# A change to a kernel

A Trainium2 kernel in raw Bass. Each change is traced through the code before it is run; then its result is given, and at the end why.

## The inputs

From the reference program:

~~~python
D_MODEL = 1024
BATCH = 1
SEQ = 256
DEPTH = 2
DEC_BATCH = 1
DEC_SEQ = 1024
PAST_LEN = 256
GRID_W = 64
N_HEADS = 16
HEAD_DIM = D_MODEL // N_HEADS
WIN_H = 8
WIN_W = 16
Q_BW = WIN_W
KEY_BW = 2 * WIN_W
CTX_QBLOCK = 128
D_FF = ((8 * D_MODEL // 3 + 255) // 256) * 256
N_BANDS = 16
PE_DIM = 1 + 2 * N_BANDS
FILT_W = 64
MOD_SHIFT = 0.05
DECAY_MIN = math.log(1e2) / 1.5
DECAY_MAX = math.log(1e2) / 0.3
N_HY = (DEPTH + 1) // 2
N_NA = DEPTH // 2
ALPHA = (2 * DEPTH) ** 0.25
BETA = (8 * DEPTH) ** -0.25
LN_EPS = 1e-5
kernel_name = "hyena_natten_deepnorm_dit_step"
_drawn_inputs = setup_inputs
def setup_inputs(seed: int = 0) -> dict:
    key = jax.random.key(seed)
    ks = iter(jax.random.split(key, 40))
    f32 = jnp.float32
    def nrm(shape, scale):
        return jax.random.normal(next(ks), shape, f32) * scale
    D = D_MODEL
    return {
        "x_prompt": nrm((BATCH, SEQ, D), 1.0),
        "x_sample": nrm((DEC_BATCH, DEC_SEQ, D), 1.0),
        "cache_k": nrm((DEC_BATCH, N_NA, N_HEADS, PAST_LEN, HEAD_DIM), 1.0),
        "cache_v": nrm((DEC_BATCH, N_NA, N_HEADS, PAST_LEN, HEAD_DIM), 1.0),
        "c": nrm((DEC_BATCH, D), 1.0),
        "c_ctx": nrm((D,), 1.0),
        "ada_w": nrm((DEPTH, D, 6 * D), 0.5 * D ** -0.5),
        "ada_b": nrm((DEPTH, 6 * D), 0.02),
        "ln1_g": 1.0 + nrm((DEPTH, D), 0.02),
        "ln1_b": nrm((DEPTH, D), 0.02),
        "ln2_g": 1.0 + nrm((DEPTH, D), 0.02),
        "ln2_b": nrm((DEPTH, D), 0.02),
        "ffn_w_in": nrm((DEPTH, D, 2 * D_FF), D ** -0.5),
        "ffn_w_out": nrm((DEPTH, D_FF, D), BETA * D_FF ** -0.5),
        "hy_w_in": nrm((N_HY, D, 3 * D), D ** -0.5),
        "hy_sconv_w": nrm((N_HY, 3, 3 * D), 3 ** -0.5),
        "hy_sconv_b": nrm((N_HY, 3 * D), 0.02),
        "hy_pe_w1": nrm((N_HY, PE_DIM, FILT_W), PE_DIM ** -0.5),
        "hy_pe_b1": nrm((N_HY, FILT_W), 0.02),
        "hy_pe_w2": nrm((N_HY, FILT_W, FILT_W), FILT_W ** -0.5),
        "hy_pe_b2": nrm((N_HY, FILT_W), 0.02),
        "hy_pe_w3": nrm((N_HY, FILT_W, 2 * D), FILT_W ** -0.5),
        "hy_sin_freq": 1.0 + nrm((N_HY, 2, FILT_W), 0.1),
        "hy_decay": jax.random.uniform(next(ks), (N_HY, 2 * D), f32, DECAY_MIN, DECAY_MAX),
        "hy_bias": nrm((N_HY, D), 1.0),
        "hy_w_out": nrm((N_HY, D, D), BETA * D ** -0.5),
        "na_w_qkv": nrm((N_NA, D, 3 * D), D ** -0.5),
        "na_rpb": nrm((N_NA, N_HEADS, 2 * WIN_H - 1, 2 * WIN_W - 1), 0.1),
        "na_w_out": nrm((N_NA, D, D), BETA * D ** -0.5),
    }
def setup_inputs(seed=0):
    import zlib
    import numpy as np
    out = dict(_drawn_inputs(seed))
    spreads = {}
    factors = {'cache_k': 8.0, 'cache_v': 7.547, 'na_rpb': 64.0}
    for name, (base, spread) in spreads.items():
        noise = np.random.default_rng([zlib.crc32(name.encode()), seed]).standard_normal(out[name].shape)
        drawn = base * np.exp(spread * noise) if base else spread * noise
        out[name] = __import__('jax').numpy.asarray(drawn.astype(out[name].dtype))
    for name, factor in factors.items():
        out[name] = (out[name] * factor).astype(out[name].dtype)
    return out
~~~

## The kernel

This version passes the check below. Parts that the changes do not touch are left out, as marked.

~~~python
import concourse.bass as bass
from concourse import mybir
from collections import namedtuple
from contextlib import ExitStack
import math
import numpy as np
F32 = mybir.dt.float32
F32R = mybir.dt.float32r
BF16 = mybir.dt.bfloat16
ALU = mybir.AluOpType
ACT = mybir.ActivationFunctionType
AX = mybir.AxisListType
D = 1024
KT = D // 128
LS, LP = 1024, 256
TOK = LS + LP
# ... lines 17 to 35 left out
def hyena_natten_step(nc, t):
    ctx = ExitStack()
    with ctx:
        names = [0]
        def sb(name, shape, dt=F32, where=ctx):
            names[0] += 1
            return where.enter_context(nc.sbuf_tensor(f"{name}_{names[0]}", shape, dt))
        def sem(name, where=ctx):
            names[0] += 1
            if where is ctx:
                return ctx.enter_context(nc.semaphore(f"{name}_{names[0]}"))
# ... lines 47 to 93 left out
        def load_entry(sp, c, src, i=None, n=0, width=1024):
# ... lines 95 to 97 left out
        def split_hi(act, c, i=None, n=0, width=1024, used=None):
# ... lines 99 to 104 left out
            act.activation(wh[:, s, 0:width], raw[:, s, 0:width], ACT.Copy).then_inc(w_hi, 1)
# ... lines 106 to 141 left out
        banks = psum.enter_context(nc.psum_tensor("ps_front", [128, 4096], F32))
        with stage() as st:
# ... lines 144 to 183 left out
            pg, pta = [banks[:, 1536 * g:1536 * g + 1536] for g in range(2)], banks[:, 3072:4096]
            pt, pa = pta[:, 0:512], pta[:, 512:1024]
            pe_ad = pg[1][:, 1024:1024 + 2 * E_PE]
# ... lines 187 to 211 left out
            ps_mlp = (pg[0], pta)
            ROWS = {10 * q + j + 2: 6 * q + j for q in range(3) for j in range(2 * (16 - E_PE) // 3)}
            LAST_ROW = max(ROWS)
            def bank(s):
                return pg[0][:, s % 3 * 512:s % 3 * 512 + 512]
            def gbank(g):
                return pg[1][:, g % 2 * 512:g % 2 * 512 + 512]
# ... lines 219 to 229 left out
            def pin(j):
                return pg[(j + 1) % 2]
# ... lines 232 to 388 left out
            def _(act):
                def basis_hi(j):
                    act.wait_ge(bs_in[j], 16)
                    act.activation(basis_part(j, 0)[:, 0:basis_width(j)], basis_raw(j), ACT.Copy).then_inc(bs_hi, 1)
# ... lines 393 to 396 left out
                def w3_high(q):
# ... lines 398 to 400 left out
                    act.activation(w3h[q % 2], w3[:, q % 2, :, :], ACT.Copy).then_inc(w3_hi, 1)
# ... lines 402 to 406 left out
                def pq_high(g):
# ... lines 408 to 412 left out
                    act.activation(pq_h[g // 10 % 2][:, g % 10, :, :], pq[:, g % 2, :, :], ACT.Copy).then_inc(ph_ok, 1)
                def odd_half(s):
# ... lines 415 to 417 left out
                    act.activation(odd[s % 2], bank(s)[:, 256:512], ACT.Copy).then_inc(odd_ok, 1)
                def x_high(k):
# ... lines 420 to 424 left out
                    for p, (p0, p1) in enumerate(PARTS):
                        ins = act.activation(xk(k, 0)[:, p0:p1], xr[k // 4][:, k % 4, 1, p0:p1], ACT.Identity,
                                             scale=aff[:, 0, k, p:p + 1], bias=aff[:, 1, k, p:p + 1])
                    ins.then_inc(xh_ok, 1)
                def sine(layer, h):
# ... lines 430 to 433 left out
                    else:
                        act.activation(hd2[:, c0:c1], arg[:, c0:c1], ACT.Sin, scale=-TURN).then_inc(sin_ok, 1)
                        act.wait_ge(sin_ok, 2 * layer + h + 1)
                        act.activation(hs[:, c0:c1], hd2[:, c0:c1], ACT.Copy).then_inc(hs_hi, 1)
# ... lines 438 to 480 left out
                def high(i, cc, r):
                    b0, b1, src = TR[r]
                    act.wait_ge(tr, 1 + i * 6 + (3 * cc + r + 1))
                    act.activation(t_h[:, b0:b1, slice(i * 256 + 128 * cc, i * 256 + 128 * cc + 128)],
                                   src[:, 0:128 * (b1 - b0)].rearrange("p (b c) -> p b c", c=128),
                                   ACT.Copy).then_inc(th_ok, 1)
                for i in range(4):
                    for cc in range(2):
                        for role in range(3):
# ... lines 490 to 510 left out
                            act.activation(dst[:, :], pin(j)[:, 0:TOK], ACT.Identity,
                                           scale=tile[:, 0, 1:2], bias=tile[:, 0, 3:4]).then_inc(z_ok, 1)
# ... lines 513 to 665 left out
            def _(pe):
# ... lines 667 to 699 left out
                def transform(s):
# ... lines 701 to 707 left out
                    ntaps, first = (4, (0, 4)) if j < 8 else (1, (8, 9))
                    wh_j, wl_j = basis_part(j, 0), basis_part(j, 1)
                    ph, pl = pq_h[q % 2], pq_l[q % 2]
                    for side in range(2):
                        for k in range(ntaps):
                            blk = (side * ntaps + k) * 128
                            for term, (w, x) in enumerate(((wh_j, ph), (wh_j, pl), (wl_j, ph))):
                                last = pe.matmul(bank(s)[:, 256 * side:256 * side + 256], w[:, blk:blk + 128],
                                                 x[:, first[side] + k, j % 2, :], start=k == 0 and term == 0,
# ... lines 717 to 780 left out
        with stage() as st:
# ... lines 782 to 809 left out
            b_in, bh_ok, bl_ok, sx_in, an_ok, yp_ok, ya, yb2, g_ok, ah_ok, al_ok = [
                sem(n, st) for n in ("b_in", "bh_ok", "bl_ok", "sx_in", "an_ok", "yp_ok", "ya", "yb", "g_ok", "ah_ok", "al_ok")]
# ... lines 812 to 817 left out
            def high_two(act, j):
                c = e0 + 2 + j
                act.wait_ge(w_loaded[c % 2], 16 * (c // 2) + 16)
                act.activation(x2_h[:, j, :], raw[:, c % 2, :], ACT.Copy).then_inc(w_hi, 1)
# ... lines 822 to 828 left out
            def _(sp):
# ... lines 830 to 837 left out
                def load_inverse(n):
# ... lines 839 to 841 left out
                    sp.dma_start(ist[:, :], src).then_inc(b_in, 16)
# ... lines 843 to 900 left out
            def _(act):
                def ctx_high(n):
                    act.wait_ge(y_ok, 18 + 2 * (n // 2))
                    act.activation(yc_h[:, n, :], yc[:, n, :], ACT.Copy).then_inc(ch_ok, 1)
# ... lines 905 to 908 left out
                def inverse_high(f):
                    act.wait_ge(b_in, 16 * f + 16)
                    act.activation(piece(ib_h, f), raw_piece(), ACT.Copy).then_inc(bh_ok, 1)
                for f in range(8):
                    load_spectrum(f, 0)
                    load_spectrum(f, 1)
                    if f == 0:
                        act.activation(gate[:, :], pf[1][:, 0:TOK], ACT.Identity, scale=conv_p[:, 23, 1:2],
                                       bias=conv_p[:, 23, 3:4]).then_inc(z_ok, 1)
# ... lines 918 to 929 left out
                for j in range(2):
                    act.wait_ge(y67_in, 32)
                    act.activation(wh[:, (e0 + j) % 2, 768:1024], y67[:, j, :], ACT.Copy).then_inc(h67_ok, 1)
# ... lines 933 to 936 left out
                for c in range(8):
# ... lines 938 to 942 left out
                    act.activation(an[:, :], pi[c % 2][1], ACT.Copy).then_inc(an_ok, 1)
# ... lines 944 to 951 left out
                    act.activation(yt[:, LS:TOK], pc[:, 256 * c:256 * c + 256], ACT.Copy).then_inc(yp_ok, 1)
# ... lines 953 to 955 left out
                    act.activation(a_h[:, c, :], yt[:, :], ACT.Copy).then_inc(ah_ok, 1)
# ... lines 957 to 1018 left out
            def _(pe):
                for f in range(9):
# ... lines 1021 to 1025 left out
                    if f < 8:
                        for pm in range(2):
                            first = 4 * ((pm + f) % 2)
                            last = products(pe, ef0 + f, [
                                (4 * pm + k, t_h[:, first + k, :], t_l[:, first + k, :],
# ... lines 1031 to 1083 left out
                            pe.wait_ge(cl_ok, 4)
                            for n in range(8):
                                last = context(n)
                            last.then_inc(c_mm, 1)
        psum.close()
        e0 += E_INV
        wsh = E_INV
        NORM = namedtuple("NORM", "units ends prod acc sq s2_ok s1_ok stat cst sd rc dg bc xc xn hi xm_ok lo")
        ORDER = (2, 0, 1)
        shared = []
        def first_att(place):
            return (place("q_hl0", 92672, [128, 2, TOK], F32R), place("k_hl0", 70144, [128, 1536], F32R),
                    place("mask", 65536, [128, 6, 384], BF16),
                    nc.alloc_sbuf_tensor_at(names_of("rpb_t"), [128, 2, 16, RPB_W], F32, offset=base_w).ap())
        def names_of(name):
            names[0] += 1
            return f"{name}_{names[0]}"
        def load_qk(sp, q, k, pair, hh, q_done, k_done):
            rows = slice(64 * hh, 64 * hh + 64)
            for hl in range(2):
                for half in range(2):
                    sp.dma_start(q[64 * half:64 * half + 64, hl, :].bitcast(F32), q_d[hl, pair, rows, :]).then_inc(q_done, 16)
            for hl in range(2):
                sp.dma_start(k[64 * hl:64 * hl + 64, :].bitcast(F32), k_d[hl, pair, rows, :]).then_inc(k_done, 16)
        def load_bias(sp, bias, pair, hh, done):
            for r in range(8):
                table = t["rpb"][pair * 2 + hh, :]
                src = bass.AP(table.tensor, table.offset + ((r + 1) * RPB_W - 15), [[1, 16], [1, 16 * RPB_W]])
                sp.dma_start(bias[16 * r:16 * r + 16, hh, :, :].rearrange("p a b -> p (a b)"), src).then_inc(done, 16)
        def qkv_parts(st, e0, place, pg, px, n2, y_out):
            vwh, vwl = [place(n, 32768 * b, [128, KT, D], F32R) for b, n in enumerate(("vw_hi", "vw_lo"))]
            zf = place("z_f32", 65536, [128, 2, TOK])
# ... lines 1116 to 1122 stand in the diff
                sem(n, st) for n in ("ch_ok", "cl_ok", "c_out", "zf_ok", "zh_ok", "zl_ok", "v_mm", "vh_ok", "vl_ok", "vf_ok")]
            q_e, k_e, b_e, ms_in, ms_ok = [sem(n, st) for n in ("q_e", "k_e", "b_e", "ms_in", "ms_ok")]
            EV = e0 + 16
            VM = (8, 9, 0, 1, 2, 3, 4, 5, 6, 7)
            att = first_att(place)
            shared.append(att)
            m_raw = nc.alloc_sbuf_tensor_at("mask_raw", [128, 768], F32, offset=base_w + 4096).ap()
            def qkv_sp_in(sp):
                def cache_in(n):
                    if n < 2:
                        src = t["cache_kt"][8 * n:8 * n + 8, :, :].rearrange("(a h) d k -> (h d) a k", h=2)
                        dst = zf[:, n, 0:1024].rearrange("p (a k) -> p a k", k=256)
                    else:
                        src = t["cache_v"][4 * n - 8:4 * n - 4, :, :, :].rearrange("a k b d -> k a (b d)")
                        dst = zc[:, n - 2, 0:1024].rearrange("p (a k) -> p a k", k=256)
                    sp.dma_start(dst, src).then_inc(c_in[n], 16)
                sp.wait_ge(n2.acc, 24)
                for n in range(4):
                    cache_in(n)
                load_entry(sp, e0 + 2, wsrc(e0 + 2 - wsh))
            def qkv_sp(sp):
                def cache_out(n):
                    for hl, x in enumerate((vwh, vwl)):
                        if n < 2:
                            sp.dma_start(k_d[hl, 4 * n:4 * n + 4, :, TOK:1536].rearrange("a p k -> p a k"),
                                         x[:, n, :].bitcast(F32).rearrange("p (a k) -> p a k", k=256)).then_inc(c_out, 16)
                        else:
                            for blk in range(2):
                                sp.dma_start(vc_d[4 * n - 8:4 * n - 4, :, blk, hl, :].rearrange("a k d -> k a d"),
                                             x[:, n, :].bitcast(F32).rearrange("p (a b d) -> p a b d", a=4, b=2)[:, :, blk, :]
                                             ).then_inc(c_out, 16)
                for n in range(4):
# ... lines 1155 to 1158 left out
                def tile(i, j, kind):
# ... lines 1160 to 1164 left out
                        else:
                            sp.dma_start(k_d[hl, i * 2 + j, :, 0:TOK], x[:, j, :].bitcast(F32)).then_inc(z_out[j], 16)
                    if kind:
                        sp.dma_start(t["nk"][i * 2 + j, :, :], zf[:, j, LS:TOK]).then_inc(z_out[j], 16)
                with sp.Fori(0, 4) as i:
                    for j in range(2):
                        load_entry(sp, e0 + 4 + j, wsrc(i * 2 + (e0 + 4 + j - wsh)), i, 2)
                        tile(i, j, 0)
                with sp.Fori(0, 3) as i:
                    for j in range(2):
                        load_entry(sp, e0 + 12 + j, wsrc(i * 2 + (e0 + 12 + j - wsh)), i, 2)
                        tile(i, j, 1)
                for c in range(EV + 2, EV + 10):
                    load_entry(sp, c, wsrc(c - wsh))
                tile(3, 0, 1)
                tile(3, 1, 1)
                q0, k0, mask, bias = att
                for n, m in enumerate(VM):
                    sp.wait_ge(vl_ok, 2 * n + 2)
                    sp.dma_start(v_d[128 * m:128 * m + 128, :, :, :], zv[n % 2].bitcast(F32)).then_inc(v_out[n % 2], 16)
                    if n < 2:
                        sp.wait_ge(vf_ok, 2 * n + 2)
                        sp.dma_start(t["nv"][128 * m - LS:128 * m - LS + 128, :], zf[:, n, 0:1024]).then_inc(c_out, 16)
                    if n == 2:
                        for j in range(2):
                            sp.wait_ge(z_out[j], 1 + 32 * 4 + 48 * 4)
                        sp.wait_ge(c_out, 16 * 14)
                        load_qk(sp, q0, k0, 0, 0, q_e, k_e)
                        sp.wait_ge(w_split, EV + 10)
                        load_bias(sp, bias, 0, 0, b_e)
                    if 3 <= n < 6:
                        if n > 3:
# ... lines 1197 to 1205 stand in the diff
                def cache_lo(n):
                    pool.wait_ge(ch_ok, n + 1)
                    pool.tensor_tensor(vwl[:, n, :], (zf, zc)[n // 2][:, n % 2, 0:1024], vwh[:, n, :].bitcast(F32),
                                       ALU.subtract).then_inc(cl_ok, 1)
                cache_lo(0)
                split_lo(pool, e0 + 2)
                cache_lo(1)
                cache_lo(2)
                split_lo(pool, e0 + 3)
                cache_lo(3)
                with pool.Fori(0, 6) as i:
                    for j in range(2):
                        split_lo(pool, e0 + 4 + j, i, 2)
                for k in range(KT):
                    pool.wait_ge(w_hi, EV + k + 1)
                    pool.tensor_tensor(vwl[:, k, :], raw[:, (EV + k) % 2, :], vwh[:, k, :].bitcast(F32),
                                       ALU.subtract).then_inc(w_split, 1)
                for j in range(2):
                    split_lo(pool, EV + 8 + j)
            def qkv_act(act):
                act.sem_inc(z_out[0], 1)
                act.sem_inc(z_out[1], 1)
                act.wait_ge(y_out, 16 * 24)
                for n in range(4):
                    act.wait_ge(c_in[n], 16)
                    act.activation(vwh[:, n, :], (zf, zc)[n // 2][:, n % 2, 0:1024], ACT.Copy).then_inc(ch_ok, 1)
                def tile(i, j, kind):
                    n = 8 * kind + j
                    act.wait_ge(w_used, i * 2 + (e0 + n + 1))
                    if kind == 0:
                        act.wait_ge(cl_ok, 1 + j)
                        act.wait_ge(z_out[j], i * 32 + 1)
                    else:
                        act.wait_ge(z_out[j], i * 48 + 129)
                    act.activation(zf[:, j, :], pg[j][:, 0:TOK], ACT.Copy,
                                   scale=1.0 if kind else -HD ** -0.5).then_inc(zf_ok, 1)
                    act.wait_ge(zf_ok, i * 2 + (n + 1))
                    if kind == 0:
                        act.activation(blocked(zh[:, j, 0:LS]), zf[:, j, 0:LS].rearrange("p (r j c) -> p r j c", j=4, c=16),
                                       ACT.Copy)
                        act.activation(zh[:, j, LS:TOK], zf[:, j, LS:TOK], ACT.Copy).then_inc(zh_ok, 1)
                    else:
                        act.activation(zh[:, j, :], zf[:, j, :], ACT.Copy).then_inc(zh_ok, 1)
                with act.Fori(0, 4) as i:
                    for j in range(2):
                        split_hi(act, e0 + 2 + j, i, 2)
                        tile(i, j, 0)
                with act.Fori(0, 3) as i:
                    for j in range(2):
                        split_hi(act, e0 + 10 + j, i, 2)
                        tile(i, j, 1)
                act.wait_ge(c_out, 16 * 12)
                for k in range(KT):
                    c = EV + k
                    act.wait_ge(w_loaded[c % 2], 16 * (c // 2) + 16)
                    act.activation(vwh[:, k, :], raw[:, c % 2, :], ACT.Copy).then_inc(w_hi, 1)
                tile(3, 0, 1)
                tile(3, 1, 1)
                for n in range(20):
# ... lines 1265 to 1272 stand in the diff
                    act.wait_ge(v_mm, n + 1)
                    if n == 0:
                        act.wait_ge(z_out[0], 1 + 32 * 4 + 48 * 4)
                        act.wait_ge(z_out[1], 1 + 32 * 4 + 48 * 4)
# ... lines 1277 to 1285 stand in the diff
                    dve.wait_ge(zh_ok, i * 2 + (n + 1))
                    if kind == 0:
                        dve.wait_ge(cl_ok, 3 + j)
                        dve.tensor_tensor(blocked(zl[:, j, 0:LS]), zf[:, j, 0:LS].rearrange("p (r j c) -> p r j c", j=4, c=16),
                                          blocked(zh[:, j, 0:LS].bitcast(F32)), ALU.subtract)
                        dve.tensor_tensor(zl[:, j, LS:TOK], zf[:, j, LS:TOK], zh[:, j, LS:TOK].bitcast(F32),
                                          ALU.subtract).then_inc(zl_ok, 1)
                    else:
                        dve.tensor_tensor(zl[:, j, :], zf[:, j, :], zh[:, j, :].bitcast(F32),
                                          ALU.subtract).then_inc(zl_ok, 1)
                for kind in range(2):
                    with dve.Fori(0, 4) as i:
                        for j in range(2):
                            tile(i, j, kind)
                for n in range(20):
                    m, h = n // 2, n % 2
                    dve.wait_ge(vh_ok, n + 1)
                    if n == 0:
                        dve.wait_ge(z_out[0], 1 + 32 * 4 + 48 * 4)
# ... lines 1305 to 1311 stand in the diff
                if j == 0:
                    pe.wait_ge(n2.acc, 23 + ci)
                else:
                    pe.wait_ge(n2.acc, 24)
                    pe.wait_ge(n2.s2_ok, 21)
                for k in ks:
                    pe.wait_ge(n2.lo, 8 * ci + k + 1)
                    products(pe, e0 + j, [(k, a_h[:, k, :], a_l[:, k, :], pg[j])], (CHUNKS[ORDER[ci]],),
                             k == 0, k == KT - 1)
            def qkv_pe(pe):
                for j in range(2):
                    for k in range(KT):
                        pe.wait_ge(n2.lo, 16 + k + 1)
                        last = products(pe, e0 + j, [(k, a_h[:, k, :], a_l[:, k, :], pg[j])], (CHUNKS[ORDER[2]],),
                                        k == 0, k == KT - 1)
                    last.then_inc(w_used, 1)
                with pe.Fori(0, 7) as i:
                    for j in range(2):
                        pe.wait_ge(w_split, i * 2 + (e0 + j + 3))
                        pe.wait_ge(zf_ok, i * 2 + (j + 1))
                        products(pe, e0 + j, [(k, a_h[:, k, :], a_l[:, k, :], pg[j]) for k in range(KT)],
# ... lines 1333 to 1341 stand in the diff
                            pe.wait_ge(w_split, EV + k + 1)
# ... lines 1343 to 1349 stand in the diff
        def stage_rest(layer, e0):
            ef = e0 + E_OUT
            eq = ef + E_FFN
            last_layer = layer == 1
            with stage() as st:
                order2 = ORDER
                base = nc.sbuf_base
                sb("arena", [128, 25728], F32, st)
                def place(name, at_byte, shape, dt=F32):
                    return nc.alloc_sbuf_tensor_at(f"{name}_l{layer}", shape, dt, offset=base + at_byte).ap()
                xt = place("x_t", 0, [128, KT, TOK])
                s1 = place("sum_x", 40960, [128, TOK])
                s2 = place("sum_xx", 46080, [128, TOK])
                cb = place("silu_c", 40960, [128, 2, 1024])
                sg = place("hid", 51200, [128, TOK])
                aw = place("ada_w", 56320, [128, 1024])
                hh = place("hid_hi", 60416, [128, 2, 2, TOK], F32R)
                hl = place("hid_lo", 80896, [128, 2, 2, TOK], F32R)
                aw2 = place("ada_w2", 60416, [128, 1024])
                cb0 = place("silu_c0", 80896, [128, 2, 1024])
                diag = place("diag", 78848, [128, 4, 128])
                xm = place("xm2", 95232, [128, 2, 512])
                xm_e = place("xm_end", 51200, [128, 2, 512])
                a_f = nc.alloc_sbuf_tensor_at(f"a_hi_f32_l{layer}", [128, KT, TOK], F32, offset=base_a).ap()
                tail = CHUNKS[order2[2]][0]
                diag_e = a_f[:, 0:4, 768:896]
                cm = place("st_in", 101376, [128, 16])
                cv = place("st_var", 101440, [128, 8])
                cd = place("st_sd", 101472, [128, 8])
                cr = place("st_r", 101504, [128, 8])
                acc_a = place("ada_acc", 101536, [128, 10, 2])
                pg = [st.enter_context(nc.psum_tensor(f"ps_r{layer}{g}", [128, 1536], F32)) for g in range(2)]
                px = st.enter_context(nc.psum_tensor(f"ps_x{layer}", [128, 1024], F32))
# ... lines 1383 to 1396 left out
                if not last_layer:
                    qkv_sp_in, qkv_sp, qkv_pool, qkv_act, qkv_dve, qkv_first, qkv_pe = qkv_parts(st, eq, place, pg, px, n2, y_out)
# ... lines 1399 to 1408 left out
                def bank(n, w):
                    return pg[n % 4 // 3][:, n % 4 % 3 * 512:n % 4 % 3 * 512 + w]
                sq = pg[1][:, 512:1536].rearrange("p (n c) -> p n c", c=512)
# ... lines 1412 to 1487 left out
                def _(pe):
                    def stat(ln, ci):
# ... lines 1490 to 1497 left out
                        small = pg[1] if last else px
# ... lines 1499 to 1507 left out
                    def means(ln, ci):
# ... lines 1509 to 1511 left out
                        pe.matmul(px[:, 0:c1 - c0], meanw[:, :], s1[:, c0:c1], start=True, stop=True).then_inc(ln.stat, 1)
                    def spread(ln, ci):
# ... lines 1514 to 1516 left out
                        pe.matmul(px[:, 512:512 + w].rearrange("p (a b) -> p a b", b=128), meanw[:, :], d,
# ... lines 1518 to 1539 left out
                    def first(j, ci, ks=range(KT)):
                        pe.wait_ge(w_split, ef + j + 1)
                        for k in ks:
                            pe.wait_ge(n1.lo, 8 * ci + k + 1)
                            last = products(pe, ef + j, [(k, a_h[:, k, :], a_l[:, k, :], pg[j])], (CHUNKS[ORDER[ci]],),
# ... lines 1545 to 1547 left out
                    def step_in(i, e, r):
                        if r is None:
                            pe.wait_ge(n1.acc, 23)
                            first(0, 0)
                            pe.wait_ge(n1.acc, 24)
                            first(0, 1, range(3))
                            stat(n1, 2)
                            first(1, 0)
                            first(0, 1, range(3, 5))
                            means(n1, 2)
                            spread(n1, 2)
                            first(0, 1, range(5, 8))
                            first(1, 1)
                            first(0, 2)
                            first(1, 2)
                        for j in range(2 if r is None else 0, 4):
# ... lines 1564 to 1569 left out
                            products(pe, e + j, [(k, a_h[:, k, :], a_l[:, k, :], pg[j % 2]) for k in range(KT)],
                                     CHUNKS).then_inc(w_used, 1)
                    def step_out(i, e, r):
                        pe.wait_ge(hl_ok, at(2 * i + 2, r, 4))
                        for m in range(8):
# ... lines 1575 to 1580 left out
                            last = products(pe, e + m // 4, [(2 * (m % 4) + k, hh[:, i % 2, k, :], hl[:, i % 2, k, :],
                                                              pg[m % 2]) for k in range(2)], CHUNKS)
                            last.then_inc(w_used if m % 4 == 3 else out_mm, 1)
                    rounds(step_in, step_out, False)
                    def end_pair(i, m, ci):
# ... lines 1586 to 1598 left out
                        for k in range(2):
# ... lines 1600 to 1604 left out
                            for term, (w, x) in enumerate(((w_h, hh), (w_h, hl), (w_l, hh))):
# ... lines 1606 to 1644 left out
                def _(act):
# ... lines 1646 to 1654 left out
                    def root(ln, ci):
                        w = width(ln, ci) // 64
                        act.wait_ge(ln.cst, 4 * ci + 4)
                        act.activation(cd[:, 0:w], cv[:, 0:w], ACT.Sqrt, bias=eps[:, :]).then_inc(ln.sd, 1)
                    def modulate(ln, ci, ks):
                        c0, c1 = CHUNKS[chunk(ln, ci)]
                        p = int(c0 >= LS)
                        for k in ks:
                            q = 8 * ci + k
                            act.wait_ge(ln.xn, q + 1)
                            act.activation(a_h[:, k, c0:c1], xt[:, k, c0:c1], ACT.Identity,
                                           scale=aff[:, 0, k, p:p + 1], bias=aff[:, 1, k, p:p + 1]).then_inc(ln.hi, 1)
                            if q >= 2:
                                act.wait_ge(ln.lo, q - 1)
                            act.activation((xm if ln is n1 else xm_e)[:, q % 2, 0:c1 - c0], xt[:, k, c0:c1], ACT.Identity,
                                           scale=aff[:, 0, k, p:p + 1], bias=aff[:, 1, k, p:p + 1]).then_inc(ln.xm_ok, 1)
                    def final(ci, ks):
                        c0, c1 = CHUNKS[order2[ci]]
                        for k in ks:
                            act.wait_ge(n2.xn, 8 * ci + k + 1)
                            act.activation(xt[:, k, c0:c1], xt[:, k, c0:c1], ACT.Identity, scale=ln_p[:, 4 * layer + 2, k:k + 1],
                                           bias=ln_p[:, 4 * layer + 3, k:k + 1]).then_inc(xa_ok, 1)
                    for k in range(KT):
                        act.wait_ge(x_in[k], 16)
                        if layer == 0:
                            act.activation(xt[:, k, :], xt[:, k, :], ACT.Copy, scale=ALPHA).then_inc(xs_ok, 1)
                        else:
                            act.activation(xt[:, k, :], xt[:, k, :], ACT.Identity, scale=axs[:, 0, k:k + 1],
                                           bias=axs[:, 1, k:k + 1]).then_inc(xs_ok, 1)
# ... lines 1684 to 1711 left out
                    def end_high(j):
# ... lines 1713 to 1715 left out
                        act.activation(end_slot(a_h, j), end_raw(c), ACT.Copy).then_inc(w_hi, 1)
                    def step_in(i, e, r):
                        for k in range(2):
# ... lines 1719 to 1721 left out
                            act.activation(sg[:, :], pg[0][:, 0:TOK], ACT.Silu).then_inc(silu, 1)
# ... lines 1723 to 1727 left out
                            act.activation(hh[:, i % 2, k, :], sg[:, :], ACT.Copy).then_inc(hh_ok, 1)
# ... lines 1729 to 1732 left out
                            if r is None:
                                for n in range(4 * k, 4 * k + 4):
                                    act.activation(xt[:, n, :], xt[:, n, :], ACT.Identity, scale=axs[:, 0, n:n + 1],
                                                   bias=axs[:, 1, n:n + 1]).then_inc(xa_ok, 1)
# ... lines 1737 to 1767 left out
                def _(pool):
# ... lines 1769 to 1806 left out
                    def step_in(i, e, r):
                        for k in range(2):
                            split_lo(pool, e + 2 + 2 * k, r, 12)
                            if r == 4 and i == 2 and k == 1:
# ... lines 1811 to 1813 left out
                                pool.tensor_tensor(hl[:, 0, k, c0:c1], sg[:, c0:c1], hh[:, 0, k, c0:c1].bitcast(F32),
                                                   ALU.subtract).then_inc(hl_e, 1)
                                pool.tensor_tensor(hl[:, 0, k, 0:LS], sg[:, 0:LS], hh[:, 0, k, 0:LS].bitcast(F32),
# ... lines 1817 to 1823 left out
                            pool.tensor_tensor(hl[:, i % 2, k, :], sg[:, :], hh[:, i % 2, k, :].bitcast(F32),
# ... lines 1825 to 1844 left out
                def _(dve):
# ... lines 1846 to 1866 left out
                    def variance(ln, ci):
# ... lines 1868 to 1872 left out
                        small = pg[1] if ci == 2 else px
# ... lines 1874 to 1891 left out
                    def normalise(ln, ci, k0):
# ... lines 1893 to 1895 left out
                        for k in (k0, k0 + 1):
                            dve.tensor_tensor(xt[:, k, c0:c1], xt[:, k, c0:c1], px[:, 0:c1 - c0],
# ... lines 1898 to 1900 left out
                        for k in (k0, k0 + 1):
                            dve.wait_ge(ln.xc, 8 * ci + k + 1)
                            dve.tensor_tensor(xt[:, k, c0:c1], xt[:, k, c0:c1], px[:, 512:512 + c1 - c0],
                                              ALU.mult).then_inc(ln.xn, 1)
                    def ada_row(n, w, vec, done, r=None):
                        for q in range(2):
                            if n or q or r is not None:
                                dve.wait_ge(done, at(2 * n + q + (r is not None), r, 20))
                            dve.tensor_tensor_reduce(out=px[:, :], in0=w[:, :], in1=vec[:, q, :], scale=1.0, scalar=0.0,
# ... lines 1910 to 1961 left out
                    def step_in(i, e, r):
                        for k in range(2):
# ... lines 1964 to 1978 left out
                            dve.tensor_tensor(sg[:, :], sg[:, :], pg[1][:, 0:TOK], ALU.mult).then_inc(gated, 1)
# ... lines 1980 to 1984 left out
                    def step_out(i, e, r):
# ... lines 1986 to 1989 left out
                        for m in range(8):
# ... lines 1991 to 1996 left out
                            for p, (p0, p1) in enumerate(PARTS):
                                ins = dve.scalar_tensor_tensor(xt[:, m, p0:p1], pg[m % 2][:, p0:p1], gate[:, p:p + 1],
# ... lines 1999 to 2028 left out
        with stage() as st:
            U, G = 20, 10
# ... lines 2031 to 2041 left out
            q0, k0, mask, bias = shared[0]
# ... lines 2043 to 2049 left out
            b_in = [sem("bias_in0", st), sem("bias_in1", st)]
# ... lines 2051 to 2056 left out
            def unit(u):
                hh, n = u % U // 10, u % 10
                return (hh, n // 2, n % 2) if n < 8 else (hh, None, n - 8)
# ... lines 2060 to 2063 left out
            def unit_at(i, c):
                return i * U + c
# ... lines 2066 to 2081 left out
                return 640 if local(u) else 256
            def views(a, i, g):
                hh, j, _ = unit(2 * g)
                rows = slice(64 * hh, 64 * hh + 64)
                if j is None:
                    return a[rows, i, LS:TOK], ps_o[rows, 0:256]
                return grid(a[rows, i, 0:LS], 0, 16, 16 * j, 16), ps_o[rows, 0:256].rearrange("p (r c) -> p r c", c=16)
            def run(eng, prologue, step):
                prologue()
                step(0, 0, False)
                for i in range(7):
                    for g in range(1, G + 1):
                        step(i, g, False)
                for g in range(1, G + 1):
                    step(7, g, True)
            def scored(g, last):
                return not (last and g >= G - 1)
            @block.sync
            def _(sp):
                def load_v(pair, n):
                    if n < 4:
                        v = v_d[0:LS, pair, :, :].rearrange("(b r c) s d -> r c b (s d)", r=4, c=GW)
                        for r in range(4):
                            sp.dma_start(vt[32 * r:32 * r + 32, 4 * n:4 * n + 4, :, :].rearrange("p b s d -> p b (s d)").bitcast(F32),
                                         v[r, BANDS[n]:BANDS[n] + 32, :, :]).then_inc(v_in[n], 16)
                    elif n == 4:
                        sp.dma_start(vt[:, 16 + 4 * (pair % 2):18 + 4 * (pair % 2), :, :].bitcast(F32), vc_d[pair, :, :, :, :]).then_inc(v_in[4 + pair % 2], 16)
                    else:
                        sp.dma_start(vt[:, 18 + 4 * (pair % 2):20 + 4 * (pair % 2), :, :].rearrange("p b s d -> p b (s d)").bitcast(F32),
                                     v_d[LS:TOK, pair, :, :].rearrange("(b k) s d -> k b (s d)", k=128)).then_inc(v_in[6 + pair % 2], 16)
                for j in range(2):
                    sp.wait_ge(v_out[j], 16 * 5)
# ... lines 2114 to 2120 stand in the diff
                    load_v(i, 4)
                    load_v(i, 5)
                    sp.wait_ge(s_mm, unit_at(i, 10 - U))
                    load_qk(sp, qq[0], kk[0], i, 0, kq_in[0], kq_in[0])
                    sp.wait_ge(bm_ok, local_at(i, 8 - 16))
                    load_bias(sp, bias, i, 0, b_in[0])
                    for n in range(3):
                        sp.wait_ge(pv_mm, group_at(i, PV0 + 6 + n - G))
                        load_v(i, n)
                    sp.wait_ge(s_mm, unit_at(i, 20 - U))
                    load_qk(sp, qq[1], kk[1], i, 1, kq_in[1], kq_in[1])
                    sp.wait_ge(bm_ok, local_at(i, 16 - 16))
                    sp.wait_ge(pv_mm, group_at(i, PV0 + 9 - G))
                    load_v(i, 3)
                    load_bias(sp, bias, i, 1, b_in[1])
            @block.tensor
            def _(pe):
                def scores(i, u):
                    hh, j, half = unit(u)
                    first = i * 96 + 96 * (u // U) + 96 * hh
                    if u % 10 == 0 and first:
                        pe.wait_ge(kq_in[hh], first)
                    if u >= 2:
                        pe.wait_ge(sm_ok, unit_at(i, u - 1))
                    out = ps_s[u % 2]
                    c0 = LS + 128 * half if j is None else 256 * j + 128 * half
                    if j is None:
                        parts = ((out[:, 0:256], kk[hh][:, LS:TOK]),)
                    else:
                        k = kk[hh][:, 0:LS]
                        parts = ((out[:, 0:256], kk[hh][:, TOK:1536]),
                                 (out[:, 256:512].rearrange("p (r c) -> p r c", c=32), grid(k, 4 * half, 8, BANDS[j], 32)),
                                 (out[:, 512:640].rearrange("p (r c) -> p r c", c=32), grid(k, 4 * half + 8, 4, BANDS[j], 32)))
                    for dst, keys in parts:
                        for hl in range(2):
                            last = pe.matmul(dst, qq[hh][:, hl, c0:c0 + 128], keys, start=hl == 0, stop=hl == 1)
                    last.then_inc(s_mm, 1)
                def turn(dst, u, b):
                    return pe.transpose(dst, pb[:, u % U % 4, 128 * b:128 * b + 128], ident[:, :])
# ... lines 2160 to 2174 left out
                def mix(i, g):
                    hh, j, _ = unit(2 * g)
                    if g == 0:
                        pe.wait_ge(v_in[4 + i % 2], 16 * (i // 2) + 16)
                    if hh == 0:
# ... lines 2180 to 2216 left out
            def _(act):
                def exps(i, u):
                    p, q = pb[:, u % U % 4, 0:width(u)], stat[:, u % 4, :]
                    act.wait_ge(sm_ok, unit_at(i, u + 1))
                    act.activation(p, p, ACT.Exp, scale=-1.0, bias=q[:, 0:1], accum_out=q[:, 1:2]).then_inc(p_exp, 1)
                def high_local(i, u):
# ... lines 2223 to 2225 left out
                    act.activation(p_loc(pth, u), ps_l[u % 2][:, 0:384].rearrange("p (b n) -> p b n", n=128),
                                   ACT.Copy).then_inc(hl_ok, 1)
                def high_ctx(i, g):
                    act.wait_ge(tc_mm, unit_at(i, 2 * g + 2))
                    if g:
                        act.wait_ge(pv_mm, group_at(i, PV0 + g - 1))
                    act.activation(p_ctx(pth, g), ps_c[:, :].rearrange("p (b n) -> p b n", n=128),
                                   ACT.Copy).then_inc(hc_ok, 1)
                def out_high(i, g):
                    act.wait_ge(pv_mm, group_at(i, PV0 + g + 1))
                    dst, src = views(a_h, i, g)
                    act.activation(dst, src, ACT.Copy).then_inc(oh_ok, 1)
                def prologue():
                    act.activation(stat[:, 0, 3:4], eps[:, :], ACT.Exp)
                    exps(0, 0)
                    exps(0, 1)
                def step(i, g, last):
                    turned = not (last and g == G)
                    if turned and local(2 * g):
                        high_local(i, 2 * g)
                    if scored(g, last):
                        exps(i, 2 * g + 2)
                    if turned and local(2 * g):
                        high_local(i, 2 * g + 1)
                    if turned:
                        high_ctx(i, g)
                    if scored(g, last):
                        exps(i, 2 * g + 3)
                    if g:
                        out_high(i, g - 1)
                run(act, prologue, step)
            @block.gpsimd
            def _(pool):
                def bias_mask(i, u):
                    if not local(u):
                        return
# ... lines 2262 to 2268 stand in the diff
                    pool.tensor_tensor(bm[:, u % 2, 256:640].rearrange("p (r c) -> p r c", c=32),
                                       mask[:, 3 * half + BIAS_T[j], :].rearrange("p (r c) -> p r c", c=32),
                                       backwards(bias[:, hh, 4 * half:4 * half + 12, 31 - x:63 - x]),
                                       ALU.subtract).then_inc(bm_ok, 1)
                def norm(i, u):
                    p = pb[:, u % U % 4, 0:width(u)]
                    pool.wait_ge(rr_ok, unit_at(i, u + 1))
                    pool.sem_inc(turn, 1)
                    pool.tensor_scalar(p, p, stat[:, u % 4, 2:3], 1.0, ALU.mult, ALU.mult).then_inc(pn_ok, 1)
                def prologue():
                    pool.memset(bm[:, :, 0:256], 0.0)
                    for u in range(3):
                        bias_mask(0, u)
                    norm(0, 0)
                    bias_mask(0, 3)
                    norm(0, 1)
                def step(i, g, last):
                    for half in range(2):
                        if not (last and g >= G - 2):
                            bias_mask(i, 2 * g + 4 + half)
                        if scored(g, last):
                            norm(i, 2 * g + 2 + half)
                run(pool, prologue, step)
            @block.vector
            def _(dve):
                def minima(i, u):
                    w = width(u)
                    dve.wait_ge(s_mm, unit_at(i, u + 1))
                    if local(u):
                        dve.wait_ge(bm_ok, local_at(i, locals_before(u) + 1))
                    else:
                        dve.wait_ge(bm_ok, local_at(i, locals_before(u)))
# ... lines 2301 to 2304 left out
                    dve.tensor_tensor_reduce(out=pb[:, u % U % 4, 0:w], in0=ps_s[u % 2][:, 0:w], in1=bm[:, u % 2, 0:w],
# ... lines 2306 to 2477 left out
~~~

## The check

Each version is built for the chip and then run in the instruction-level simulator with its race detector on. The run must end, and the outputs must be finite and agree with the reference within bounds. A version can fail by a data race, a semaphore race, a deadlock, NaN or inf, wrong values, a read of memory that it has not written, or a refusal by the build. The simulator fills memory that was never written with NaN and refuses most reads of bytes that still belong to an earlier tile. The race detector takes semaphore waits and drains, with what follows from them, as order. Queue order serves between TensorE's matmuls and transposes, except in the row-tile case below; on another engine it does not order a compute instruction's write after an earlier compute instruction's read, whatever the distance. It also counts as data races, when nothing orders them, two engines on one PSUM bank and 32-partition quadrant, reads included; two matmuls from different row tiles of one tiling mode into one bank and quadrant; and two Pool instructions in which different Q7 cores both read or both write the same 16 partitions, the cores being counted from each operand's start partition. A wait on an engine's compute instruction covers its earlier compute instructions. Most reads of SBUF or PSUM bytes last written under another tensor's name are refused, padding included.

## Change 1, to the kernel above

~~~diff
--- before.py
+++ after.py
@@ -1116,7 +1116,7 @@
             zh, zl = [place(n, 75776 + 10240 * b, [128, 2, TOK], F32R) for b, n in enumerate(("z_hi", "z_lo"))]
             zc = place("z_cache", 86016, [128, 2, TOK])
             zv = [place(f"z_v{n}", 76288 + 8192 * n, [128, 8, 2, 128], F32R) for n in range(2)]
-            pv = [px[:, 0:512], px[:, 512:1024]]
+            pv = [px[:, 0:512], px[:, 512:1024], pg[0][:, 0:512], pg[0][:, 512:1024]]
             c_in = [sem(f"c_in{j}", st) for j in range(4)]
             z_out = [sem(f"z_out{j}", st) for j in range(2)]
             ch_ok, cl_ok, c_out, zf_ok, zh_ok, zl_ok, v_mm, vh_ok, vl_ok, vf_ok = [
@@ -1197,9 +1197,12 @@
                             sp.wait_ge(ms_ok, n - 3)
                         sp.dma_start(m_raw[:, :], t["mask"].rearrange("p a b -> p (a b)")[:, 768 * (n - 3):768 * (n - 2)]
                                      ).then_inc(ms_in, 16)
+                    if n == 7:
+                        sp.wait_ge(ms_ok, 3)
+                        load_bias(sp, bias, 0, 1, b_e)
                 sp.wait_ge(q_e, 64)
                 sp.wait_ge(k_e, 32)
-                sp.wait_ge(b_e, 128)
+                sp.wait_ge(b_e, 256)
             def qkv_pool(pool):
                 pool.wait_ge(y_out, 16 * 24)
                 pool.wait_ge(n2.bc, 3)
@@ -1265,8 +1268,8 @@
                     m, h = n // 2, n % 2
                     if n in (4, 6):
                         split_hi(act, EV + 6 + n // 2)
-                    if n in (12, 14, 16):
-                        c = n // 2 - 6
+                    if n in (10, 12, 14):
+                        c = n // 2 - 5
                         act.wait_ge(ms_in, 16 * c + 16)
                         act.activation(att[2].rearrange("p a b -> p (a b)")[:, 768 * c:768 * c + 768], m_raw[:, :],
                                        ACT.Copy).then_inc(ms_ok, 1)
@@ -1277,9 +1280,9 @@
                     elif m >= 2 and h == 0:
                         act.wait_ge(v_out[m % 2], 16 * (m // 2))
                     act.activation(zv[m % 2][:, 4 * h:4 * h + 4, 0, :],
-                                   pv[h][:, :].rearrange("p (n d) -> p n d", d=128), ACT.Copy).then_inc(vh_ok, 1)
+                                   pv[n % 4][:, :].rearrange("p (n d) -> p n d", d=128), ACT.Copy).then_inc(vh_ok, 1)
                     if m < 2:
-                        act.activation(zf[:, m, 512 * h:512 * h + 512], pv[h][:, :], ACT.Copy).then_inc(vf_ok, 1)
+                        act.activation(zf[:, m, 512 * h:512 * h + 512], pv[n % 4][:, :], ACT.Copy).then_inc(vf_ok, 1)
             def qkv_dve(dve):
                 def tile(i, j, kind):
                     n = 8 * kind + j
@@ -1305,7 +1308,7 @@
                         dve.wait_ge(z_out[1], 1 + 32 * 4 + 48 * 4)
                     if m < 2:
                         dve.wait_ge(vf_ok, n + 1)
-                    dve.tensor_tensor(zv[m % 2][:, 4 * h:4 * h + 4, 1, :], pv[h][:, :].rearrange("p (n d) -> p n d", d=128),
+                    dve.tensor_tensor(zv[m % 2][:, 4 * h:4 * h + 4, 1, :], pv[n % 4][:, :].rearrange("p (n d) -> p n d", d=128),
                                       zv[m % 2][:, 4 * h:4 * h + 4, 0, :].bitcast(F32), ALU.subtract).then_inc(vl_ok, 1)
             def qkv_first(pe, j, ci, ks=range(KT)):
                 pe.wait_ge(w_split, e0 + j + 1)
@@ -1333,9 +1336,10 @@
                                  CHUNKS).then_inc(w_used, 1)
                 for n in range(20):
                     m, h = n // 2, n % 2
-                    if n >= 2:
-                        pe.wait_ge(vl_ok, n - 1)
+                    if n >= 4:
+                        pe.wait_ge(vl_ok, n - 3)
                     if n == 2:
+                        pe.wait_ge(zf_ok, 15)
                         pe.sem_inc(w_used, 8)
                     for k in range(KT):
                         if n == 0:
@@ -1343,7 +1347,7 @@
                         c0 = 128 * VM[m]
                         xh, xl = a_h[:, k, c0:c0 + 128], a_l[:, k, c0:c0 + 128]
                         for term, (x, w) in enumerate(((xh, vwh), (xh, vwl), (xl, vwh))):
-                            last = pe.matmul(pv[h][:, :], x, w[:, k, 512 * h:512 * h + 512],
+                            last = pe.matmul(pv[n % 4][:, :], x, w[:, k, 512 * h:512 * h + 512],
                                              start=k == 0 and term == 0, stop=k == KT - 1 and term == 2)
                     last.then_inc(v_mm, 1)
             return qkv_sp_in, qkv_sp, qkv_pool, qkv_act, qkv_dve, qkv_first, qkv_pe
@@ -2114,7 +2118,6 @@
                 for n in (0, 4, 1, 2, 3, 5):
                     load_v(0, n)
                 load_qk(sp, qq[1], kk[1], 0, 1, kq_in[1], kq_in[1])
-                load_bias(sp, bias, 0, 1, b_in[1])
                 for i in range(1, 8):
                     if i >= 2:
                         sp.wait_ge(pv_mm, group_at(i, PV0 - G))
@@ -2262,7 +2265,7 @@
                     hh, j, half = unit(u)
                     if u >= 2:
                         pool.wait_ge(sm_ok, unit_at(i, u - 1))
-                    first = i * 128 + 128 * (u // U) + 128 * hh
+                    first = i * 128 + 128 * (u // U)
                     if u % 10 == 0 and first:
                         pool.wait_ge(b_in[hh], first)
                     x = BIAS_X[j]
~~~

### Trace

1. The hunks, in order.
- H1: `pv` grows to four PSUM views: two banks of `px`, plus `pg[0][:, 0:512]` and `pg[0][:, 512:1024]`.
- H2: `qkv_sp` at n == 7 adds `wait_ge(ms_ok, 3)` and `load_bias(sp, bias, 0, 1, b_e)`; the final `b_e` wait goes from 128 to 256.
- H3: ACT's mask copies move from n = 12, 14, 16 to n = 10, 12, 14 (`ms_in`, `ms_ok`, `m_raw`).
- H4, H5: ACT and DVE read `pv[n % 4]`.
- H6, H7: PE waits `vl_ok >= n - 3` from n = 4, adds `wait_ge(zf_ok, 15)` at n == 2, and writes `pv[n % 4]`.
- H8: the attention stage drops `load_bias(sp, bias, 0, 1, b_in[1])`.
- H9: Pool's `first` loses `+ 128 * hh`.

2. First write into `pg[0]`. PE trip n = 2 writes `pg[0][:, 0:512]`. Could ACT still be reading it? The reader is `act.activation(zf[:, j, :], pg[j][:, 0:TOK], ...).then_inc(zf_ok, 1)`. Its order is eight tiles of kind 0, six of kind 1, then `tile(3, 0, 1)` as increment 15 and `tile(3, 1, 1)` as 16. ACT's own wait for `tile(3, 0, 1)` is 3·2 + 8 + 1 = 15, which agrees. So `pe.wait_ge(zf_ok, 15)` covers the last read of `pg[0]`; increment 16 concerns `pg[1]`, which `pv` does not use. Each view is 512 fp32, one whole bank, legal for matmul output and for ACT and DVE reads.

3. Slot reuse. PE trip n overwrites the bank of trip n − 4. At n = 4, `vl_ok >= 1` means DVE finished trip 0; n = 11 waits 8 (trip 7, slot 3); n = 19 waits 16 (trip 15, slot 3). DVE trip n waits `vh_ok >= n + 1`, and `vf_ok >= n + 1` for m < 2, so both ACT reads of the bank precede the DVE read, which precedes the next PE write. No two engines share a bank at once.

4. The removed wait at n = 2. Before, `pe.wait_ge(vl_ok, 1)` preceded `pe.sem_inc(w_used, 8)`. That wait implied ACT had passed its waits `w_used >= e0 + 15` and `e0 + 16`. Can the +8 now meet ACT's wait for `e0 + 16` in `tile(3, 1, 1)` early? `zf_ok >= 15` shows only that the `e0 + 15` wait passed. The increment to `e0 + 16` rides on PE's last loop product. PE trips 0 and 1 wait `w_split >= EV + k + 1` up to EV + 8. Pool raises that only after `w_hi`, from ACT's eight `vwh` copies. These need SP's `load_entry` for EV + 2 onward, whose waits are left out. So the printed lines do not prove the product complete before the `sem_inc`. The Trainium skill, page "PSUM — Partial Sum Buffer", warns that a sequencer-side increment can fire while earlier matmuls are in flight. Here 48 matmuls of trips 0 and 1 are dispatched between that product and the `sem_inc`.

5. Consumers of the +8. It frees the weight slots for `split_hi(act, EV + 8)` and `EV + 9` at ACT n = 4 and 6 (EV + 6 + 2, EV + 6 + 3). Those write `wh`, last read by PE's loop products. By n = 4 ACT has waited `v_mm >= 4`, a completion increment on a later matmul, which covers all earlier PE work. The data side is closed. The waits inside `split_hi` and `load_entry` are left out.

6. The exposed case. ACT's wait `w_used >= e0 + 16` sits after `zf_ok` reaches 15. If the +8 landed before product 16 completed, `w_used` would read e0 + 23 and ACT would read `pg[1]` mid-accumulation. Between the +8 and the completion increment to `e0 + 16` the printed lines give only PE's queue order. The old `vl_ok >= 1` followed from `vh_ok` 1, `v_mm` 1 and so that product's completion; `zf_ok >= 15` follows only from product 15. Whether a chain through `w_split` restores it depends on hidden lines: `load_entry(EV + 2..)` reuses `raw` slots, released by `w_split`, not visibly by `w_used`. The suspicion stays open.

7. Mask copies. SP sends `m_raw` chunks at n = 3, 4, 5, after `vl_ok >= 8, 10, 12` and `ms_ok >= 0, 1, 2`. ACT at trip 10 waits `ms_in >= 16`, which needs trips 0 to 7: done earlier. Trip 12 needs `vl_ok >= 10` and `ms_ok >= 1`; trip 14 needs `vl_ok >= 12` and `ms_ok >= 2`. Each depends on earlier ACT trips only. SP at n = 2 waits `w_split >= EV + 10`, fed by `split_hi` at ACT trip 6. No cycle forms.

8. The new bias load over `m_raw`. `bias` is [128, 2, 16, RPB_W] at `base_w`; `m_raw` spans bytes 4096 to 7168 there. RPB_W is left out; at 64 the hh = 1 half is bytes 4096 to 8192 and overlaps `m_raw`. `sp.wait_ge(ms_ok, 3)` follows ACT's last read at trip 14, and that read followed `ms_in >= 48`. Earlier weight readers are covered as for hh = 0 by `w_split >= EV + 10`. SP n = 7 also needs `vl_ok >= 16`; ACT trip 18 needs `v_out[1] >= 64`, issued at n = 7 before the load. Two loads of 8 × 16 give `b_e` = 256, and only the total is awaited. The bytes are written under the `rpb_t` name before Pool reads them.

9. Pool's `first`. For hh = 0 the value is unchanged: u = 20 at i = 0 waits `b_in[0] >= 128`, pair 1's load. For hh = 1, u = 10: i = 0 gives 0, no wait, data settled by `b_e >= 256` in the previous stage, like hh = 0. i = 1 waits 128, i = 7 waits 896; SP loads `b_in[1]` seven times, 896 in all. `bias_mask` reaches u ≤ 25, so u = 30 never occurs. SP's load for pair 1 waits `bm_ok >= local_at(1, 0)`, after all pair-0 masks, which no longer need `b_in[1]`. Each later load waits on masks that follow Pool's wait, so no load fills another's count.

10. Weighing. Banks, slots, masks, bias and counts close. One place stays open: `pe.sem_inc(w_used, 8)` lost the wait that placed it after product 16 and after ACT's `e0 + 16` wait, and `zf_ok >= 15` falls one tile short. That wait could be met by either increment. The checker may accept PE queue order for the two increments, in which case the run passes; since the increment is a sequencer instruction, a semaphore race is forecast.

Verdict before the run: it fails with a semaphore race (chance of passing: 45 in 100).

### Result

The version failed with a semaphore race.

~~~text
SemaphoreRace: PE (I-13745) increments semaphore 104:w_used_18 from 139 to 147 and is not ordered after Activation (I-15015)'s wait for it >= 139, which can be met by PE (I-13685) (incremented it to 139) and also by this update: on hardware the wait may pass after either.
~~~

## Trying a fix

Step 6 found this fault: `pe.sem_inc(w_used, 8)`, raising `w_used` from 139 to 147, is unordered with ACT's wait for 139, that is `e0 + 16`, in `tile(3, 1, 1)`. PE must wait for `zf_ok` 16, raised behind that wait; 15 stops one tile short.

~~~diff
--- before.py
+++ after.py
@@ -1340,5 +1340,5 @@
                         pe.wait_ge(vl_ok, n - 3)
                     if n == 2:
-                        pe.wait_ge(zf_ok, 15)
+                        pe.wait_ge(zf_ok, 16)
                         pe.sem_inc(w_used, 8)
                     for k in range(KT):
~~~

The sixteenth `zf_ok` increment rides on ACT's copy after the `w_used` wait, so the +8 follows that wait. No cycle arises: ACT reaches this copy without PE trip 2, and the old `vl_ok >= 1` implied it too. The count ends at 16. The `pg[0]` read stays covered. What remains is a fault that the first one hid, in the left-out `split_hi` or `load_entry` waits or in the bias layout; that looks unlikely. Chance of passing: 88 in 100.

The patched version passed the check.

The pass confirms that the `zf_ok` 16 wait ends the race and that no other fault stops this run; it was not run on a chip, and no hunk was tested alone. The patch cures the fault. PE trip 2 can no longer overlap ACT's last tile copy. "PE must wait for `zf_ok` 16" is too strong: `pe.wait_ge(vl_ok, 1)` there would also give the order. No other printed place needs mending.

## Why change 1 failed

A wait for at least a count is safe from an uncounted increment that is ordered after the wait, or after the increments that the wait counted; the message's clause that the wait may pass after either update points the same way. In the passing kernel `pe.wait_ge(vl_ok, n - 1)` gave this at n = 2, since `vl_ok` 1 follows `vh_ok` 1 from ACT's trip 0.

Harm on a chip is unsettled: whether the +8 can overtake the product that raises `w_used` to `e0 + 16`, across 48 later matmuls, is not shown.

The trace in hindsight. Steps 4, 6 and 10 decided it. One detail of step 4 is false: only trip 0 waits on `w_split`, under `if n == 0:`, and trip 1 follows it in PE's queue. The step's conclusion does not depend on it.

The failed run settles step 10's doubt: the check does not take PE queue order between the product's increment and the `sem_inc` as enough. Step 6 left the `w_split` chain to hidden lines, but for order after ACT's wait the printed code rules that chain out: the eight `w_hi` copies precede `tile(3, 1, 1)`. For order after the product's increment, the race reported shows that no hidden chain supplied it.

Steps 4 to 6 rested on the left-out `load_entry` and `split_hi`, step 8 on a guessed RPB_W of 64, step 9 on the left-out `local_at`. No second fault showed; the patched version keeps those other edits.

To carry over. When a wait is relaxed or replaced, list every semaphore increment that stood behind it, and check that each is still ordered, through the new wait or another path, after every wait that does not count it, or after the increments which that wait counts. Covering the last read of a buffer does not show this.
